# A change to a kernel

A Trainium2 kernel in raw Bass. Each change is traced through the code before it is run; then its result is given, and at the end why.

## The inputs

From the reference program:

~~~python
D_MODEL = 1024
BATCH = 1
SEQ = 1024
DEPTH = 1
DEC_BATCH = 8
DEC_SEQ = 1
PAST_LEN = 2048
PAGE_SIZE = 128
HEAD_DIM = 64
RET_WIDTH = D_MODEL // 2
RET_HEADS = RET_WIDTH // HEAD_DIM
NSA_WIDTH = D_MODEL - RET_WIDTH
NSA_HEADS = NSA_WIDTH // HEAD_DIM
NSA_KV_HEADS = 2
NSA_GROUP = NSA_HEADS // NSA_KV_HEADS
KV_WIDTH = NSA_KV_HEADS * HEAD_DIM
MIX_WIDTH = RET_WIDTH + NSA_WIDTH
N_BRANCH = 3
IN_SPLITS = (RET_WIDTH, RET_WIDTH, RET_WIDTH, RET_WIDTH, NSA_WIDTH,
             KV_WIDTH, KV_WIDTH, KV_WIDTH, KV_WIDTH, KV_WIDTH, KV_WIDTH,
             NSA_HEADS * N_BRANCH)
IN_WIDTH = 4 * RET_WIDTH + NSA_WIDTH + 6 * KV_WIDTH + NSA_HEADS * N_BRANCH
D_FF = 4 * D_MODEL
CMP_BLOCK = 64
CMP_HIDDEN = HEAD_DIM
N_SELECT = 16
WINDOW = 512
Q_BLOCK = 128
RET_CHUNK = 128
ROPE_BASE = 10000.0
EPS = 1e-6
NEG = -1e30
SCALE = HEAD_DIM ** -0.5
kernel_name = 'hymba_retnet_nsa_step'
~~~

The reference program's inputs, by name, type and shape:

~~~text
x_prompt: float32 [1, 1024, 1024]
x_sample: float32 [8, 1, 1024]
state_ret: float32 [1, 8, 8, 64, 64]
cache_cmp_k: float32 [1, 160, 128, 2, 64]
cache_cmp_v: float32 [1, 160, 128, 2, 64]
cache_sel_k: float32 [1, 160, 128, 2, 64]
cache_sel_v: float32 [1, 160, 128, 2, 64]
cache_win_k: float32 [1, 8, 512, 2, 64]
cache_win_v: float32 [1, 8, 512, 2, 64]
page_table: int32 [8, 16]
ln_pre_mix: float32 [1, 1024]
w_in: float32 [1, 1024, 3352]
ret_gn_w: float32 [1, 512]
cmp_pos_k: float32 [1, 64, 64]
cmp_w1_k: float32 [1, 64, 64, 64]
cmp_w2_k: float32 [1, 64, 64]
cmp_pos_v: float32 [1, 64, 64]
cmp_w1_v: float32 [1, 64, 64, 64]
cmp_w2_v: float32 [1, 64, 64]
w_o: float32 [1, 1024, 1024]
ln_post_mix: float32 [1, 1024]
ln_pre_ffn: float32 [1, 1024]
w_up: float32 [1, 1024, 4096]
w_down: float32 [1, 4096, 1024]
ln_post_ffn: float32 [1, 1024]
~~~

## The kernel

This version passes the check below. Parts that the changes do not touch are left out, as marked.

~~~python
import math
from contextlib import ExitStack
import numpy as np
import concourse.bass as bass
from concourse import mybir
ALU = mybir.AluOpType
ACT = mybir.ActivationFunctionType
AX = mybir.AxisListType
F32 = mybir.dt.float32
F32R = mybir.dt.float32r
BF16 = mybir.dt.bfloat16
I32 = mybir.dt.int32
P = 128
D_MODEL, SEQ, DEC = 1024, 1024, 8
HD = 64
RH, NH, G, R = 8, 8, 2, 4
PAST, PAGE, WIN = 2048, 128, 512
# ... lines 18 to 23 left out
TOK = SEQ + DEC
TN = TOK // 3
KT = D_MODEL // P
NB = SEQ // P
# ... lines 28 to 31 left out
ROWS = DEC * NH
CP = 40
_COLS = [("ident", P), ("perm", P), ("headmean", P), ("ones", P), ("causal", P), ("winlow", P),
         ("cos", TOK), ("sin", TOK), ("inner", RH * P), ("qdec", 4 * P), ("kdec", RH), ("cdec", 4),
         ("gamma", 4), ("cmpbias", NB * CP), ("cmpvalid", NB * CP),
# ... lines 37 to 46 left out
def constants():
# ... lines 48 to 63 left out
    pos = np.concatenate([np.arange(SEQ), np.full(DEC, PAST)]).astype(np.float32)
# ... lines 65 to 77 left out
    place = np.arange(CP)
    block = np.where(place % 32 < NB, 2 * (place % 32) + place // 32, SEQ)
# ... lines 80 to 83 left out
    own = row[:, None] // R == np.arange(DEC * G)[None, :]
# ... lines 85 to 89 left out
    put("headrows", row[:, None] // R == row[None, :] // R)
# ... lines 91 to 115 left out
class Memory:
    def __init__(self, nc):
# ... lines 118 to 154 left out
        self.kcpT = self.place("cmp_kT_prompt", [P, G, CP], F32, lo + 2048)
        self.vcs = self.place("cmp_v_decoded", [P, 4, P], F32, lo + 2400 - 32)
        self.vcp = self.place("cmp_v_prompt", [CP, P], F32, lo + 4416)
# ... lines 158 to 172 left out
    def __init__(self, ctx, m, ps, x_hi=None, x_lo=None):
        self.m, self.ps = m, ps
# ... lines 175 to 214 left out
def stage_prepare(nc, m, ps, io):
    with Stage(nc, "prep") as ctx:
# ... lines 217 to 230 left out
        def span(h):
            return (slice(0, 512), slice(512, 1024), slice(SEQ, TOK))[h]
# ... lines 233 to 250 left out
        def _(act):
            act.wait_ge(xs_loaded, 16)
            act.activation(junk[0:DEC, :], xs[:], ACT.Square, accum_out=sums[0:DEC, NB:NB + 1]).then_inc(squares, 1)
            for t in range(NB):
# ... lines 255 to 257 left out
                act.activation(junk[:], x[:, t, :], ACT.Square, accum_out=sums[:, t:t + 1]).then_inc(squares, 1)
# ... lines 259 to 309 left out
def stage_project(nc, m, ps, io):
    with Stage(nc, "proj") as ctx:
# ... lines 312 to 320 left out
        qd = m.place("ret_q_decayed", [P, SEQ], F32, o)
# ... lines 322 to 367 left out
        def _(pe):
            w.start(pe)
            pe.sem_inc(out_copied, 3)
            with pe.Fori(0, 4) as j:
# ... lines 372 to 386 left out
                pe.transpose(ps[0:DEC, 3, 0:P], kT[:, SEQ:TOK], m.c("ident"))
                pe.transpose(ps[0:DEC, 3, P:2 * P], vT[:, SEQ:TOK], m.c("ident")).then_inc(turned, 1)
# ... lines 389 to 401 left out
                def scores(i):
                    if i >= 2:
                        pe.wait_ge(scores_masked, j * 8 + (i - 1))
                    for h in range(2):
                        rows = slice(h * HD, (h + 1) * HD)
                        last = pe.matmul(ps[:, 3 - 2 * (i % 2) + h, 0:P], kT[rows, i * P:(i + 1) * P],
                                         qT[rows, i * P:(i + 1) * P], start=True, stop=True)
                    last.then_inc(scores_made, 1)
                pe.wait_ge(dec_state, j * 2 + 2)
                pe.wait_ge(w.bank_free, j * 12 + (3 + 12))
                scores(0)
                for b in range(DEC):
                    for h in range(2):
                        rows = slice(h * HD, (h + 1) * HD)
                        last = pe.matmul(ps[rows, 5, b:b + 1], s_new[rows, b, :], qT[rows, SEQ + b:SEQ + b + 1],
# ... lines 417 to 420 left out
                for i in range(NB):
                    if i + 1 < NB:
                        scores(i + 1)
# ... lines 424 to 436 left out
            for c in range(7):
# ... lines 438 to 443 left out
                pe.transpose(ps[0:DEC, 5, 0:P], tmpF[:, SEQ:TOK], m.c("ident")).then_inc(feat_turned, 1)
        @block.scalar
        def _(act):
# ... lines 447 to 450 left out
            with act.Fori(0, 4) as j:
# ... lines 452 to 469 left out
                for n, (cols, src) in enumerate(((slice(SEQ, TOK), ps[:, 5, 0:DEC]), (slice(0, 512), ps[:, 6, :]),
                                                 (slice(512, SEQ), ps[:, 7, :]))):
# ... lines 472 to 486 left out
        def _(dve):
# ... lines 488 to 491 left out
            with dve.Fori(0, 4) as j:
# ... lines 493 to 509 left out
                dve.tensor_tensor(qd[:].rearrange("p (b n) -> p b n", n=P), qT[:, 0:SEQ].rearrange("p (b n) -> p b n", n=P),
# ... lines 511 to 596 left out
def stage_decode(nc, m, ps, io):
    with Stage(nc, "dec") as ctx:
# ... lines 599 to 609 left out
        A = m.A
# ... lines 611 to 630 left out
        col = m.place("dec_columns", [ROWS, 16], F32, o + 2976)
# ... lines 632 to 713 left out
        def _(act):
            for n in range(5 * DEC):
# ... lines 716 to 719 left out
                if n == 3:
                    act.wait_ge(cmp_dve, 3)
                    act.activation(pc[:], pc[:], ACT.Exp, bias=col[:, 1:2], accum_out=col[:, 2:3]).then_inc(cmp_exp, 1)
# ... lines 723 to 725 left out
            act.activation(p[:, 0:PAST + 1], p[:, 0:PAST + 1], ACT.Exp, bias=col[:, 6:7], accum_out=col[:, 8:9]).then_inc(soft_exp, 1)
            act.wait_ge(soft_dve, 8)
            act.activation(p[:, PAST + 1:], p[:, PAST + 1:], ACT.Exp, bias=col[:, 7:8], accum_out=col[:, 9:10]).then_inc(soft_exp, 1)
# ... lines 729 to 734 left out
        def _(dve):
            dve.memset(qz[:], 0.0).then_inc(cleared, 1)
            for h in range(NH):
                src = m.nqT[(h % 2) * HD:(h % 2 + 1) * HD, h // 2, SEQ:TOK]
                dve.tensor_copy(qc[:, :, h], src).then_inc(q_ready, 1)
            dve.wait_ge(cleared, 1)
            for h in range(NH):
                g = h // R
                src = m.nqT[(h % 2) * HD:(h % 2 + 1) * HD, h // 2, SEQ:TOK]
                flat = qz[g * HD:(g + 1) * HD].rearrange("p b r -> p (b r)")
                dve.tensor_copy(flat[:, h:h + (ROWS + NH) * (DEC - 1) + 1:ROWS + NH], src).then_inc(q_ready, 1)
            for w, kd in enumerate((m.selkT, m.winkT)):
                for g in range(G):
                    dve.tensor_copy(knew[g * HD:(g + 1) * HD, w, :], kd[g * HD:(g + 1) * HD, g, SEQ:TOK]).then_inc(q_ready, 1)
# ... lines 749 to 754 left out
            step.done(dve.tensor_reduce(col[:, 0:1], pc[:], AX.X, ALU.max))
            step.fence(dve)
            step.done(dve.tensor_scalar(col[:, 1:2], col[:, 0:1], -1.0, None, ALU.mult))
            dve.wait_ge(cmp_exp, 1)
            dve.reciprocal(col[:, 3:4], col[:, 2:3]).then_inc(soft_dve, 1)
            dve.wait_ge(soft_dve, 1)
            step.done(dve.tensor_scalar(pc[:], pc[:], col[:, 3:4], None, ALU.mult))
# ... lines 762 to 764 left out
            step.done(dve.tensor_reduce(imp[:, 0, :].rearrange("p (h q) -> p h q", h=2),
                                        halves[:].rearrange("p (h b q g) -> p h q b g", h=2, b=4, g=G), AX.XY, ALU.add))
# ... lines 767 to 778 left out
            step.done(dve.tensor_reduce(imp[:, 2, :], gt[:], AX.X, ALU.add))
# ... lines 780 to 794 left out
            soft.done(dve.tensor_reduce(col[:, 4:5], p[:, 0:PAST + 1], AX.X, ALU.max))
            soft.fence(dve)
            soft.done(dve.tensor_scalar(col[:, 6:7], col[:, 4:5], -1.0, None, ALU.mult))
            soft.done(dve.tensor_reduce(col[:, 5:6], p[:, PAST + 1:], AX.X, ALU.max))
            soft.fence(dve)
            soft.done(dve.tensor_scalar(col[:, 7:8], col[:, 5:6], -1.0, None, ALU.mult))
            soft.done(dve.tensor_scalar(pc[:], pc[:], gates[:, 0:1], None, ALU.mult))
            for w, cols in enumerate((slice(0, PAST + 1), slice(PAST + 1, PAST + WIN + 2))):
                dve.wait_ge(soft_exp, w + 1)
                soft.done(dve.reciprocal(col[:, 10 + w:11 + w], col[:, 8 + w:9 + w]))
                soft.fence(dve)
                soft.done(dve.tensor_scalar(p[:, cols], p[:, cols], col[:, 10 + w:11 + w], gates[:, 1 + w:2 + w], ALU.mult, ALU.mult))
# ... lines 807 to 809 left out
            for h in range(NH):
                g = h // R
                dve.tensor_copy(m.mixT[(h % 2) * HD:(h % 2 + 1) * HD, 4 + h // 2, SEQ:TOK],
                                ps[g * HD:(g + 1) * HD, 4, h:ROWS:NH]).then_inc(placed, 1)
def stage_compress(nc, m, ps, io):
    with Stage(nc, "comp") as ctx:
# ... lines 816 to 831 left out
        A = m.A
# ... lines 833 to 840 left out
        bias = m.small[:, 32:34]
# ... lines 842 to 933 left out
        def _(act):
# ... lines 935 to 943 left out
            for n, (kv, r) in enumerate(rounds):
# ... lines 945 to 949 left out
                act.activation(xh[:, 0:w], ps[:, 4 + n % 2, 0:w], ACT.Identity, bias=bias[:, kv:kv + 1]).then_inc(hidden_in, 1)
# ... lines 951 to 967 left out
        def _(dve):
            for u in range(len(units)):
                j, t = units[u]
                cols = slice(t * TN, (t + 1) * TN)
                o = m.mixT[:, j, cols]
                dve.wait_ge(mean_made, u + 1)
                dve.tensor_tensor(o, o, ps[:, u % 2, 0:TN], ALU.subtract).then_inc(centered, 1)
                dve.tensor_scalar(m.mixT[:, 4 + j, cols], m.mixT[:, 4 + j, cols], m.lnT[:, 32 + j:33 + j], None, ALU.mult).then_inc(norm_dve, 1)
                dve.wait_ge(var_made, u + 1)
                dve.tensor_scalar(rs[u % 2][:], ps[:, 2 + u % 2, 0:TN], EPS, None, ALU.add).then_inc(var_in, 1)
                dve.wait_ge(root_done, u + 1)
                dve.reciprocal(rs[u % 2][:], rs[u % 2][:]).then_inc(norm_dve, 1)
                dve.wait_ge(norm_dve, 4 * u + 2)
                dve.tensor_tensor(o, o, rs[u % 2][:], ALU.mult).then_inc(norm_dve, 1)
                dve.wait_ge(norm_dve, 4 * u + 3)
                dve.tensor_tensor(o, o, m.mixT[:, 4 + j, cols], ALU.mult).then_inc(norm_dve, 1)
            for n, (kv, r) in enumerate(rounds):
                w = 128 if r else 144
                if r == 0:
                    dve.wait_ge(hidden_made, n + 1)
                    dve.tensor_copy(bias[:, kv:kv + 1], ps[:, 4 + n % 2, 144:145]).then_inc(bias_ready, 1)
                dve.wait_ge(hidden_in, n + 1)
                dve.tensor_tensor(uh[:, 0:w], xh[:, 0:w], xh[:, 0:w], ALU.mult).then_inc(gelu_dve, 1)
                dve.wait_ge(gelu_dve, 4 * n + 1)
                dve.tensor_scalar(uh[:, 0:w], uh[:, 0:w], 0.044715, 1.0, ALU.mult, ALU.add).then_inc(gelu_dve, 1)
                dve.wait_ge(gelu_dve, 4 * n + 2)
                dve.tensor_tensor(uh[:, 0:w], uh[:, 0:w], xh[:, 0:w], ALU.mult).then_inc(gelu_dve, 1)
                dve.wait_ge(tanh_done, n + 1)
                if n:
                    dve.wait_ge(second_made, n)
                dve.scalar_tensor_tensor(hid[:, 0:w], uh[:, 0:w], 1.0, xh[:, 0:w], ALU.add, ALU.mult).then_inc(gelu_dve, 1)
def stage_attend(nc, m, ps, io):
    with Stage(nc, "att") as ctx:
        s = ctx.semaphore
        casts, sel_scores, win_scores, maxima = s("casts"), s("sel_scores"), s("win_scores"), s("maxima")
        exps, coef, cmp_valid = s("exps"), s("coef"), s("cmp_valid")
        scaled_sel, scaled_rest = s("scaled_sel"), s("scaled_rest")
        k_hi, k_lo, q_hi, q_lo, half_out = s("k_hi"), s("k_lo"), s("q_hi"), s("q_lo"), s("half_out")
        turned, copied = s("turned"), [s("copied_act"), s("copied_dve")]
        cmp_turned, cmp_copied, out_made, out_copied = s("cmp_turned"), s("cmp_copied"), s("out_made"), s("out_copied")
        PW = SEQ + WIN + P + CP
        p = [m.place(f"att_p{i}", [P, PW], F32, m.ring + 6816 * i) for i in range(3)]
        pcm = [m.place(f"att_p_cmp{i}", [P, R, CP], F32, m.ring + 20448 + 640 * i) for i in range(2)]
        col = m.place("att_columns", [P, 3, 12], F32, m.ring + 21728)
        bias_bf = m.place("att_cmp_bias", [P, NB, CP], BF16, m.ring + 21888)
        q_split = [m.place(f"att_q_split{i}", [P, NH // 2, 2, P], F32R, m.A + 57344 + 4096 * i) for i in range(2)]
        half = m.place("att_out_half", [HD, 4, P], F32, m.A + 65536)
        tok = (NB + 1) * P * 4
        o = m.N + 8 * TOK * 4
        sel_hi = m.place("sel_kT_hi", [P, G, SEQ], F32R, o)
        win_hi = m.place("win_kT_hi", [P, G, SEQ], F32R, o + 4 * tok)
        sel_lo = m.place("sel_kT_lo", [P, G, TOK], F32R, m.N + 4 * TOK * 4)
        win_lo = m.place("win_kT_lo", [P, G, TOK], F32R, m.N + 6 * TOK * 4)
        pT = [m.place(f"att_pT{i}", [P, 13, R, P], F32, m.A + 26624 * i) for i in range(2)]
        pcT = [m.place(f"att_p_cmpT{i}", [CP, R, P], F32, m.A + 53248 + 2048 * i) for i in range(2)]
        steps = [(i, g, r) for i in range(NB) for g in range(G) for r in range(R)]
        KW = WIN // P + 1
        def window(i):
            return max(0, i - KW + 1), i + 1
        groups, first_group = [], []
        for k, (i, g, r) in enumerate(steps):
            n = i + 1 + min(i + 1, KW)
            first_group.append(len(groups))
            groups += [(k, a, min(a + 4, n)) for a in range(0, n, 4)]
        first_group.append(len(groups))
        def block_cols(i, a):
            return slice(a * P, (a + 1) * P) if a <= i else slice(SEQ + (a - i - 1) * P, SEQ + (a - i) * P)
        block = ctx.enter_context(nc.Block())
        def copy_groups(k, which):
            i, g, r = steps[k]
            for n in range(first_group[k], first_group[k + 1]):
                _, a, b = groups[n]
                if n % 2 == which:
                    yield n, pT[(k // R) % 2][:, a:b, r, :], ps[:, 4 + which, 0:(b - a) * P].rearrange("p (a n) -> p a n", n=P)
        @block.tensor
        def _(pe):
            def keys(bank, g, a, w, hi, lo, q):
                for n, k in enumerate((hi, lo)):
                    if w == P:
                        last = pe.matmul(ps[:, bank, 0:2 * P].rearrange("p (a n) -> p a n", n=P), q,
                                         k[:, g, a:a + P].unsqueeze(1).broadcast_to([P, 2, P]), start=(n == 0), stop=(n == 1))
# ... lines 1049 to 1055 stand in the diff
                if g == 0 and r == 0:
                    pe.wait_ge(q_lo, 2 * i + 2)
                if k:
                    pe.wait_ge(exps, 3 * k - 2)
                for a in range(0, (i + 1) * P, 512):
# ... lines 1061 to 1066 stand in the diff
                for a in range(lo, hi, 4):
                    keys(2 + (a - lo) // 4, g, a * P, min(hi - a, 4) * P, win_hi, win_lo, q)
                    if a == lo and i >= KW - 1:
                        pe.matmul(ps[:, 2, 0:P], m.ident_bf[:], m.winlow_bf[:], start=False, stop=True, skip_group_check=True)
                    if a + 4 >= hi:
                        at = hi - 1 - lo
                        pe.matmul(ps[:, 2 + at // 4, (at % 4) * P:(at % 4 + 1) * P], m.ident_bf[:], m.causal_bf[:],
                                  start=False, stop=True, skip_group_check=True)
                rows = slice((h % 2) * HD, (h % 2 + 1) * HD)
                pe.matmul(ps[:, 3, 256:256 + CP], m.nqT[rows, h // 2, i * P:(i + 1) * P], m.kcpT[rows, g, :],
                          start=(i < KW - 1), stop=True, skip_group_check=True)
                pe.matmul(ps[:, 3, 256:256 + CP], m.ident_bf[:], bias_bf[:, i, :], start=False, stop=True,
                          skip_group_check=True).then_inc(win_scores, 1)
            def turn(k):
                i, g, r = steps[k]
                pe.wait_ge(scaled_sel, k + 1)
                pe.wait_ge(scaled_rest, 2 * (k + 1))
                for n in range(first_group[k], first_group[k + 1]):
                    _, a, b = groups[n]
                    if n >= 2:
                        pe.wait_ge(copied[n % 2], n // 2)
                    for x in range(a, b):
                        last = pe.transpose(ps[:, 4 + n % 2, (x - a) * P:(x - a + 1) * P], p[k % 3][:, block_cols(i, x)], m.c("ident"))
                    last.then_inc(turned, 1)
                if r == R - 1:
                    grp = k // R
                    if grp >= 2:
                        pe.wait_ge(out_copied, 2 * (grp - 1))
                    for x in range(R):
                        last = pe.transpose(ps[0:CP, 6 + grp % 2, x * P:(x + 1) * P], pcm[grp % 2][:, x, :], m.c("ident"))
                    last.then_inc(cmp_turned, 1)
            def output(grp):
                i, g, _ = steps[grp * R]
                n = i + 1 + min(i + 1, KW)
                lo, _ = window(i)
                last_group = first_group[(grp + 1) * R] - 1
                for x in (last_group - 1, last_group):
                    if x >= 0:
                        pe.wait_ge(copied[x % 2], x // 2 + 1)
                pe.wait_ge(cmp_copied, grp + 1)
                rows = slice(g * HD, (g + 1) * HD)
                out = [ps[e * HD:(e + 1) * HD, 6 + grp % 2, :] for e in range(2)]
                pe.matmul(out[1], m.vcp[:, rows], pcT[grp % 2][:], start=True, stop=False)
                for x in range(n):
                    v = m.sv_tok[:, x, rows] if x <= i else m.wv_tok[:, lo + x - i - 1, rows]
                    last = pe.matmul(out[x % 2], v, pT[grp % 2][:, x, :, :], start=(x == 0), stop=(x >= n - 2))
                last.then_inc(out_made, 1)
            pe.wait_ge(casts, 1)
# ... lines 1115 to 1123 stand in the diff
        @block.scalar
        def _(act):
            def split_q(i):
                for e in range(2):
                    rows = slice(e * HD, (e + 1) * HD)
                    act.activation(q_split[i % 2][rows, :, e, :], m.nqT[rows, :, i * P:(i + 1) * P], ACT.Copy).then_inc(q_hi, 1)
            act.activation(sel_hi[:], m.selkT[:, :, 0:SEQ], ACT.Copy).then_inc(k_hi, 1)
            act.activation(win_hi[:], m.winkT[:, :, 0:SEQ], ACT.Copy).then_inc(k_hi, 1)
            split_q(0)
            for k in range(len(steps) + 2):
                if k < len(steps):
                    i, g, r = steps[k]
                    grp = k // R
                    if k >= 3:
                        act.wait_ge(turned, first_group[k - 2])
                    if k >= 2 * R and r == 0:
                        act.wait_ge(cmp_turned, grp - 1)
                    c = col[:, k % 3, :]
                    act.wait_ge(maxima, 3 * k + 1)
# ... lines 1143 to 1154 stand in the diff
                    t = k - 2
                    for n, dst, src in copy_groups(t, 0):
                        act.wait_ge(turned, n + 1)
                        if t % R == 0 and t // R >= 2:
                            act.wait_ge(out_made, t // R - 1)
                        act.activation(dst, src, ACT.Copy).then_inc(copied[0], 1)
                    if t % R == R - 1:
# ... lines 1162 to 1167 stand in the diff
                for e in range(2):
                    rows, other = slice(e * HD, (e + 1) * HD), slice((1 - e) * HD, (2 - e) * HD)
                    dve.wait_ge(q_hi, 2 * i + e + 1)
                    dve.tensor_tensor(q_split[i % 2][other, :, e, :], m.nqT[rows, :, i * P:(i + 1) * P],
                                      q_split[i % 2][rows, :, e, :].bitcast(F32), ALU.subtract).then_inc(q_lo, 1)
            def add_halves(grp):
                i, g, _ = steps[grp * R]
                dve.wait_ge(out_made, grp + 1)
                if grp:
                    dve.wait_ge(out_copied, 2 * grp)
                dve.tensor_copy(half[:], ps[HD:P, 6 + grp % 2, :].rearrange("p (a n) -> p a n", n=P)).then_inc(half_out, 1)
                dve.wait_ge(half_out, grp + 1)
                for e in range(2):
                    dve.tensor_tensor(m.mixT[e * HD:(e + 1) * HD, 4 + 2 * g:6 + 2 * g, i * P:(i + 1) * P],
                                      ps[0:HD, 6 + grp % 2, :].rearrange("p (a e n) -> p e a n", e=2, n=P)[:, e],
                                      half[:].rearrange("p (a e) n -> p e a n", e=2)[:, e], ALU.add).then_inc(out_copied, 1)
            dve.tensor_copy(bias_bf[:], m.c("cmpbias").rearrange("p (a n) -> p a n", n=CP)).then_inc(casts, 1)
            for n, (k, hi, lo) in enumerate(((m.selkT, sel_hi, sel_lo), (m.winkT, win_hi, win_lo))):
                dve.wait_ge(k_hi, n + 1)
                dve.tensor_tensor(lo[:, :, 0:SEQ], k[:, :, 0:SEQ], hi[:].bitcast(F32), ALU.subtract).then_inc(k_lo, 1)
            split_q(0)
            for k in range(len(steps) + 2):
                if k < len(steps):
                    i, g, r = steps[k]
                    c = col[:, k % 3, :]
                    dve.wait_ge(sel_scores, k + 1)
                    if k >= 3:
# ... lines 1195 to 1203 stand in the diff
                    h = g * R + r
                    c = col[:, t % 3, :]
                    dve.wait_ge(exps, 3 * (t + 1))
                    dve.reciprocal(c[:, 6:9], c[:, 3:6]).then_inc(coef, 1)
                    dve.wait_ge(coef, 2 * t + 1)
                    dve.tensor_tensor(c[:, 9:12], c[:, 6:9], m.gate_tok[:, i, 3 * h:3 * h + 3], ALU.mult).then_inc(coef, 1)
                    dve.wait_ge(coef, 2 * t + 2)
                    w = (i + 1) * P
                    dve.tensor_scalar(p[t % 3][:, 0:w], p[t % 3][:, 0:w], c[:, 10:11], None, ALU.mult).then_inc(scaled_sel, 1)
                if k % 8 == 3 and k // 8 + 1 < NB:
                    split_q(k // 8 + 1)
                if k >= 2:
                    t = k - 2
                    for n, dst, src in copy_groups(t, 1):
                        dve.wait_ge(turned, n + 1)
# ... lines 1219 to 1224 stand in the diff
        @block.gpsimd
        def _(pool):
            for k, (i, g, r) in enumerate(steps):
                c = col[:, k % 3, :]
                pool.wait_ge(coef, 2 * k + 2)
                w = min(i + 1, KW) * P
                pool.tensor_scalar(p[k % 3][:, SEQ:SEQ + w], p[k % 3][:, SEQ:SEQ + w], c[:, 11:12], None, ALU.mult).then_inc(scaled_rest, 1)
                pc = pcm[(k // R) % 2][:, r, :]
                pool.tensor_tensor(pc, pc, m.c("cmpvalid")[:, i * CP:(i + 1) * CP], ALU.mult).then_inc(cmp_valid, 1)
                pool.wait_ge(cmp_valid, k + 1)
                pool.tensor_scalar(pc, pc, c[:, 9:10], None, ALU.mult).then_inc(scaled_rest, 1)
def rstd_tiles(m, ps, bank, acc, rep, sums_in, spread, mean_in, root, ready):
    def pe_part(pe):
        for t in range(3):
            sums_in(pe, t)
            pe.matmul(ps[:, bank + t, 0:TN], m.c("ones"), acc[:, t * TN:(t + 1) * TN], start=True, stop=True).then_inc(spread, 1)
    def dve_part(dve):
        for t in range(3):
            dve.wait_ge(spread, t + 1)
            dve.tensor_scalar(rep[:, t * TN:(t + 1) * TN], ps[:, bank + t, 0:TN], 1.0 / D_MODEL, EPS, ALU.mult,
                              ALU.add).then_inc(mean_in, 1)
        for t in range(3):
            dve.wait_ge(root, t + 1)
            dve.reciprocal(rep[:, t * TN:(t + 1) * TN], rep[:, t * TN:(t + 1) * TN]).then_inc(ready, 1)
    def act_part(act):
        for t in range(3):
            act.wait_ge(mean_in, t + 1)
            act.activation(rep[:, t * TN:(t + 1) * TN], rep[:, t * TN:(t + 1) * TN], ACT.Sqrt).then_inc(root, 1)
    return pe_part, act_part, dve_part
def stage_mix(nc, m, ps, io, h_rows):
    with Stage(nc, "mix") as ctx:
        s = ctx.semaphore
        w = Stream(ctx, m, ps)
        mix_hi, mix_lo = s("mix_hi"), s("mix_lo")
        x_loaded, xs_loaded = s("x_loaded"), s("xs_loaded")
        squared, summed = s("squared"), s("summed")
        spread1, mean1, root1, ready1 = s("spread1"), s("mean1"), s("root1"), s("ready1")
        spread2, mean2, root2, ready2 = s("spread2"), s("mean2"), s("root2"), s("ready2")
        x_turned, normed, h_ready, h_squared, h_summed = s("x_turned"), s("normed"), s("h_ready"), s("h_squared"), s("h_summed")
        scaled, n_hi, n_lo, h_stored = s("scaled"), s("n_hi"), s("n_lo"), s("h_stored")
        hT = m.place("mixed_then_h", [P, KT, TOK], F32, m.M)
        x = m.place("x_rows_again", [P, NB, D_MODEL], F32, m.N)
        xs = m.place("x_decoded_again", [DEC, D_MODEL], F32, m.N + 32768)
        o = m.N + 36864
        acc = m.place("square_sums", [P, TOK], F32, o)
        rep = m.place("rstd_everywhere", [P, TOK], F32, o + 4128)
        sq = [m.place(f"squares{i}", [P, TN], F32, o + 8256 + 1376 * i) for i in range(3)]
        acc2 = m.place("h_square_sums", [P, TOK], F32, o + 12384)
        tmp = [m.place(f"normed_h{i}", [P, 512], F32, o + 16512 + 2048 * i) for i in range(2)]
        nrm = [m.place(f"h_normed{i}", [P, TOK], F32, m.N + 4128 * i) for i in range(3)]
        src = io["w_o"][0].rearrange("(kt p) n -> p kt n", p=P)
        units = [(kt, h) for h in range(3) for kt in range(KT)]
        CH = KT
        def span(h):
            return (slice(0, 512), slice(512, 1024), slice(SEQ, TOK))[h]
        pe_rstd1, act_rstd1, dve_rstd1 = rstd_tiles(m, ps, 3, acc, rep, lambda pe, t: pe.wait_ge(summed, 3 * KT + 3),
                                                    spread1, mean1, root1, ready1)
        pe_rstd2, act_rstd2, dve_rstd2 = rstd_tiles(m, ps, 3, acc2, rep, lambda pe, t: pe.wait_ge(h_summed, len(units)),
                                                    spread2, mean2, root2, ready2)
        def add_h(dve, u):
            kt, h = units[u]
            cols = span(h)
            dve.wait_ge(h_squared, u + 1)
            if u:
                dve.wait_ge(h_summed, u)
            dve.tensor_tensor(acc2[:, cols], acc2[:, cols], tmp[u % 2][:, 0:cols.stop - cols.start], ALU.add).then_inc(h_summed, 1)
        block = ctx.enter_context(nc.Block())
        @block.sync
        def _(sp):
            sp.dma_start(x[:], io["x_prompt"][0].rearrange("(t p) d -> p t d", p=P)).then_inc(x_loaded, 16)
            sp.dma_start(xs[:], io["x_sample"][:, 0, :]).then_inc(xs_loaded, 16)
            with sp.Fori(0, CH // 2) as i:
                for t in range(2):
                    w.load(sp, i * 2 + t, t, src[:, :, bass.ds(i * (2 * P) + t * P, P)])
            for kt in range(KT):
                sp.wait_ge(h_ready, 2 * KT + kt + 1)
                sp.dma_start(h_rows[:, kt], hT[:, kt, :]).then_inc(h_stored, 16)
            sp.wait_ge(h_stored, 16 * KT)
        @block.tensor
        def _(pe):
# ... lines 1305 to 1496 left out
def stage_out(nc, m, ps, io, h_rows):
    with Stage(nc, "out") as ctx:
# ... lines 1499 to 1559 left out
        def _(pe):
            pe_rstd(pe)
            for u, (b, c) in enumerate(units):
# ... lines 1563 to 1565 left out
                cols = slice(b * P, (b + 1) * P) if b < NB else slice(SEQ, TOK)
# ... lines 1567 to 1574 left out
        ps = ctx.enter_context(nc.psum_tensor("psum", [P, 8, 512], F32))
# ... lines 1576 to 1587 left out
_ROWS_P, _ROWS_S = (1, 1, SEQ, G, HD), (1, DEC, 1, G, HD)
_OUTS = [("y_prompt", (1, SEQ, D_MODEL)), ("y_sample", (DEC, 1, D_MODEL)),
# ... lines 1590 to 1614 left out
~~~

## The check

Each version is built for the chip and then run in the instruction-level simulator with its race detector on. The run must end, and the outputs must be finite and agree with the reference within bounds. A version can fail by a data race, a semaphore race, a deadlock, NaN or inf, wrong values, a read of memory that it has not written, or a refusal by the build. The simulator fills memory that was never written with NaN and refuses most reads of bytes that still belong to an earlier tile.

## Change 1, to the kernel above

~~~diff
--- before.py
+++ after.py
@@ -1049,7 +1049,7 @@
                     else:
                         last = pe.matmul(ps[:, bank, 0:w], q, k[:, g, a:a + w], start=(n == 0), stop=(n == 1))
                 return last
-            def scores(k):
+            def sel_keys(k):
                 i, g, r = steps[k]
                 h = g * R + r
                 q = q_split[i % 2][:, h // 2, h % 2, :]
@@ -1061,6 +1061,10 @@
                     keys(a // 512, g, a, min(512, (i + 1) * P - a), sel_hi, sel_lo, q)
                 pe.matmul(ps[:, i // 4, (i % 4) * P:(i % 4 + 1) * P], m.ident_bf[:], m.causal_bf[:], start=False, stop=True,
                           skip_group_check=True).then_inc(sel_scores, 1)
+            def other_keys(k):
+                i, g, r = steps[k]
+                h = g * R + r
+                q = q_split[i % 2][:, h // 2, h % 2, :]
                 if k:
                     pe.wait_ge(exps, 3 * k)
                 lo, hi = window(i)
@@ -1115,9 +1119,11 @@
             pe.wait_ge(k_lo, 2)
             for k in range(len(steps) + 2):
                 if k < len(steps):
-                    scores(k)
+                    sel_keys(k)
                 if k >= 2:
                     turn(k - 2)
+                if k < len(steps):
+                    other_keys(k)
                 if k % R == 3 and k > R:
                     output(k // R - 1)
             output(len(steps) // R - 1)
@@ -1143,12 +1149,6 @@
                     w = (i + 1) * P
                     act.activation(p[k % 3][:, 0:w], ps[:, 0:2, :].rearrange("p a n -> p (a n)")[:, 0:w], ACT.Exp,
                                    bias=c[:, 1:2], accum_out=c[:, 4:5]).then_inc(exps, 1)
-                    act.wait_ge(maxima, 3 * k + 3)
-                    w = min(i + 1, KW) * P
-                    act.activation(p[k % 3][:, SEQ:SEQ + w], ps[:, 2:4, :].rearrange("p a n -> p (a n)")[:, 0:w], ACT.Exp,
-                                   bias=c[:, 2:3], accum_out=c[:, 5:6]).then_inc(exps, 1)
-                    act.activation(pcm[grp % 2][:, r, :], ps[:, 3, 256:256 + CP], ACT.Exp, bias=c[:, 0:1],
-                                   accum_out=c[:, 3:4]).then_inc(exps, 1)
                 if k % 8 == 2 and k // 8 + 1 < NB:
                     split_q(k // 8 + 1)
                 if k >= 2:
@@ -1162,6 +1162,14 @@
                         grp = t // R
                         act.wait_ge(cmp_turned, grp + 1)
                         act.activation(pcT[grp % 2][:], ps[0:CP, 6 + grp % 2, :].rearrange("p (a n) -> p a n", n=P), ACT.Copy).then_inc(cmp_copied, 1)
+                if k < len(steps):
+                    grp = k // R
+                    act.wait_ge(maxima, 3 * k + 3)
+                    w = min(i + 1, KW) * P
+                    act.activation(p[k % 3][:, SEQ:SEQ + w], ps[:, 2:4, :].rearrange("p a n -> p (a n)")[:, 0:w], ACT.Exp,
+                                   bias=c[:, 2:3], accum_out=c[:, 5:6]).then_inc(exps, 1)
+                    act.activation(pcm[grp % 2][:, r, :], ps[:, 3, 256:256 + CP], ACT.Exp, bias=c[:, 0:1],
+                                   accum_out=c[:, 3:4]).then_inc(exps, 1)
         @block.vector
         def _(dve):
             def split_q(i):
@@ -1195,9 +1203,6 @@
                         dve.wait_ge(scaled_sel, k - 2)
                         dve.wait_ge(scaled_rest, 2 * (k - 2))
                     dve.tensor_reduce(c[:, 1:2], ps[:, 0:2, :].rearrange("p a n -> p (a n)")[:, 0:(i + 1) * P], AX.X, ALU.max, negate=True).then_inc(maxima, 1)
-                    dve.wait_ge(win_scores, k + 1)
-                    dve.tensor_reduce(c[:, 2:3], ps[:, 2:4, :].rearrange("p a n -> p (a n)")[:, 0:min(i + 1, KW) * P], AX.X, ALU.max, negate=True).then_inc(maxima, 1)
-                    dve.tensor_reduce(c[:, 0:1], ps[:, 3, 256:256 + CP], AX.X, ALU.max, negate=True).then_inc(maxima, 1)
                 if 1 <= k <= len(steps):
                     t = k - 1
                     i, g, r = steps[t]
@@ -1219,6 +1224,12 @@
                         if t % R == 0 and t // R >= 2:
                             dve.wait_ge(out_made, t // R - 1)
                         dve.tensor_copy(dst, src).then_inc(copied[1], 1)
+                if k < len(steps):
+                    i, g, r = steps[k]
+                    c = col[:, k % 3, :]
+                    dve.wait_ge(win_scores, k + 1)
+                    dve.tensor_reduce(c[:, 2:3], ps[:, 2:4, :].rearrange("p a n -> p (a n)")[:, 0:min(i + 1, KW) * P], AX.X, ALU.max, negate=True).then_inc(maxima, 1)
+                    dve.tensor_reduce(c[:, 0:1], ps[:, 3, 256:256 + CP], AX.X, ALU.max, negate=True).then_inc(maxima, 1)
                 if k % R == 0 and k > R:
                     add_halves(k // R - 2)
             add_halves(len(steps) // R - 1)
~~~

### Trace

1. Hunks in order.
   - PE: `scores(k)` becomes `sel_keys(k)` (banks 0-1, `sel_scores`, waits `q_lo` and `exps >= 3*k-2`) and `other_keys(k)` (banks 2-3, `win_scores`, waits `exps >= 3*k`). `other_keys` gets its own `i, g, r`, `h`, `q`.
   - PE loop: `sel_keys(k)`, `turn(k-2)` (banks 4-5, sometimes 6-7), `other_keys(k)`, `output`.
   - ACT: the wait `maxima >= 3*k+3` and the window and compressed exps leave the head and go after the copies of step k-2. `grp` is set again.
   - DVE: `win_scores >= k+1` and the two reduces on banks 2-3 move after the copies of step k-2 and before `add_halves`. `i, g, r, c` are set again.
   - Pool is untouched.

2. Names. On ACT, the moved block uses `i`, `r`, `c`, `grp`, `w`. The block for t = k-2 rebinds `t`, `n`, `dst`, `src`, `grp`; `copy_groups` and `split_q` have their own scopes. `i`, `r`, `c` therefore still belong to `steps[k]`, and `grp = k // R` is restored. On DVE the t = k-1 block rebinds `i, g, r, c`, and the moved block resets them with `i, g, r = steps[k]` and `c = col[:, k % 3, :]`. In `other_keys`, `rows` needs `h`, `keys` needs `q`, and both are defined. No stale name is left.

3. Semaphore counts. `exps` is incremented on ACT alone, still as selected, window, compressed: after head k it is 3k+1, after the tail 3k+3. `maxima` is incremented on DVE alone: 3k+1 after the selected maximum, 3k+3 after the other two. Waits 3k-2, 3k, 3k+1, 3k+3 and DVE's `exps >= 3 * (t + 1)` keep their meaning, and no foreign increment can meet them.

4. Does it deadlock at the first trips?
   - k=0: PE passes `casts` and `k_lo >= 2`, waits `q_lo >= 2`, writes bank 0, has no turn, then does `other_keys(0)` without an `exps` wait. DVE raises `maxima` to 1, skips the k-1 and k-2 blocks, waits `win_scores >= 1`, ends at `maxima` 3. ACT reaches `exps` 1, then 3.
   - k=1: PE needs `exps >= 1`, then `exps >= 3`. DVE needs `sel_scores >= 2`, writes `maxima` 4, then t=0 waits `exps >= 3`, which ACT's tail 0 supplies. It scales, then waits `win_scores >= 2`.
   - k=2: PE issues `sel_keys(2)` on `exps >= 4` (ACT head 1), then `turn(0)` needs `scaled_sel >= 1` (DVE at k=1) and `scaled_rest >= 2` (Pool after `coef >= 2`, also DVE at k=1). For i=0, n=2, so one group, n=0. ACT does head 2, `split_q(1)`, copies group 0; only then does it wait `maxima >= 9`. DVE does t=1 on `exps >= 6`, then waits `win_scores >= 3`; PE gets there after `turn(0)`. Progress is complete.

5. Middle trip: can `turn(k-2)` block `other_keys(k)` while a copier waits for `other_keys(k)`? For i=7 a step has n = 8+5 = 13, hence four groups. The later groups wait `copied[n % 2] >= n // 2`, partly on copies of the same turn. ACT makes its copies after head k, which needs `maxima >= 3k+1`, which needs `sel_scores >= k+1`, issued before the turn. DVE makes its copies after t = k-1, which needs `exps >= 3k`; that is the tail of ACT's iteration k-1, needing `maxima >= 3k` and `win_scores >= k` from `other_keys(k-1)`. Neither copy needs anything of `other_keys(k)`, because the moved waits on `maxima >= 3k+3` and `win_scores >= k+1` stand below the copies on both engines. The cycle does not exist.

6. Remaining waits in the group handovers.
   - `turn` with r=3 of group grp runs at k=4grp+5 and wants `out_copied >= 2*(grp-1)`, which `add_halves(grp-2)` supplies at DVE iteration 4grp.
   - That call wants `out_made >= grp-1`, from `output(grp-2)` at PE iteration 4grp-1. At 4grp DVE has just passed `win_scores >= k+1`, whose matmuls come one PE iteration later still.
   - Copies at t=4m want `out_made >= m-1`, from `output(m-2)` at k=4m-1, ahead of k=4m+2.
   - `output(grp)` at k=4grp+7 needs copies and `cmp_copied` of k=4grp+5, finished within that iteration.
   - DVE's `split_q` at k%8==3 needs `q_hi` from ACT at k%8==2, and `sel_keys` at the next multiple of 8 waits for `q_lo`. Each points backwards.

7. PSUM banks 2-3. Could `other_keys(k)` overwrite unread scores of k-1? `exps >= 3k` counts both tail exps of k-1, and those waited `maxima >= 3k`, so both readers have finished. Could ACT and DVE read bank 3 together? ACT's tail waits `maxima >= 3k+3`, after both DVE reduces. Banks 0-1: `exps >= 3k-2` follows the selected exp of k-1, itself after DVE's maximum. Banks 4 and 5: each has one copier, and each PE rewrite waits that copier's count. The Trainium skill's PSUM page says any two engines on the same bank and quadrant at once collide; each bank here has a semaphore between its users.

8. Accumulation bits. The same page says a starting matmul clears bits over its bank in the quadrants it writes. Transposes now run between the selected and window groups, but on banks 4-7. The selected group's mask matmul, its last write to banks 0-1, is issued before the turn. Inside `other_keys` the order is unchanged: for i>=4 the window keys start bank 3 and the compressed scores use `start=(i < KW - 1)` = False on cleared columns 256 to 295; for i<4 they start bank 3 themselves.

9. SBUF. The window exp writes `p[k % 3]`, whose earlier step is k-3; the wait `turned >= first_group[k - 2]` remains in the head and covers `turn(k-3)`. Meanwhile PE reads `p[(k-2) % 3]`, another buffer. `pcm[grp % 2]` keeps `cmp_turned >= grp - 1` in the head at r=0. Columns `c[:, 0:1]` and `c[:, 2:3]` are rewritten after the head's `scaled_sel` and `scaled_rest` waits for step k-3, and ACT's use of the old biases lies below the `exps` counts DVE has already waited for. `q_split` of block i-1 is rewritten by ACT at k=8i+2, after `maxima` of later steps, which follow `win_scores` of step 8i-1. All pairs remain ordered.

10. Last trips, 64 steps. At k=64 PE only turns 62; DVE's t=63 waits `exps >= 192`, given by ACT's tail at k=63; the moved blocks are skipped by `if k < len(steps)`. At k=65 `turn(63)` finds `scaled_sel` 64 and `scaled_rest` 128. The final `output(15)` and the closing `add_halves` calls read counts already reachable. Moved operands are unchanged in engine, shape and memory, so legality does not change.

11. Weighing. The riskiest spot is `other_keys(k)` behind `turn(k-2)`, which would hang if a copier waited first for window scores; `act.wait_ge(maxima, 3 * k + 3)` and `dve.wait_ge(win_scores, k + 1)` both sit after the copies, and `pe.wait_ge(exps, 3 * k)` guards banks 2-3. No fault was found on the printed lines, and the forecast is a pass.

Verdict before the run: it passes the check (chance of passing: 95 in 100).

### Result

The version passed the check.

## Why change 1 passed

A near version read memory that it had not written, or went out of bounds:

~~~text
RuntimeError: Attempt to read data for sbuf tensor att_p_cmp1_9075 (id: 91) accessed memory that's potentially conflicting with
  - wlo1_61 (line 161, 
~~~

From that version to this one:

~~~diff
--- before.py
+++ after.py
@@ -1164,4 +1164,5 @@
                         act.activation(pcT[grp % 2][:], ps[0:CP, 6 + grp % 2, :].rearrange("p (a n) -> p a n", n=P), ACT.Copy).then_inc(cmp_copied, 1)
                 if k < len(steps):
+                    grp = k // R
                     act.wait_ge(maxima, 3 * k + 3)
                     w = min(i + 1, KW) * P
~~~

The change moves the compressed exp on ACT below the block for `t = k - 2`. That block executes `grp = t // R` whenever `t % R == R - 1`, and the moved line writes `pcm[grp % 2][:, r, :]`. Here `grp = k // R` at the top of the moved block sets the name back to step k before the write.

The near version differs only by lacking that line. First trip by hand: at k=5, t=3, so `grp` becomes 0 while `k // R` is 1. The exp would then write `pcm[0][:, 1, :]`. Pool at k=5 reads `pcm[(k // R) % 2][:, r, :]`, which is `pcm[1][:, 1, :]`, and nothing has written it. The message names `att_p_cmp1`, the second buffer, and bytes that may still be those of `wlo1`, which fits. The message does not print the reader; likely it is Pool's `pool.tensor_tensor(pc, pc, ...)`. No semaphore could stop this, since `exps` is raised whichever buffer is written.

The deciding rule is Python name binding in the printed code; the check's rule on another tile's bytes turns the slip into a refusal. The removed head copy needed no reset, because it stood before the rebinding. The order of waits holds as well: both copiers wait for the selected scores of step k, which the PE issues before the turn, and copy before they wait for its window scores.

The trace in hindsight. Step 2 decided it: it saw that the `t = k-2` block rebinds `grp` and closed that with `grp = k // R`, the very line the near version lacks. The ranking in step 11 put a hang behind `turn(k-2)` first, whereas the near version broke on the buffer index; steps 4 and 5 had closed the hang with lines that stand. The pass settles, for the simulator, that no deadlock, reported race or stale read arises from the move. It settles nothing about bank collisions on the chip, which step 7 argued from the semaphores; a chip was not run. No step rested on left-out lines.

To carry over. When a block moves below other code in the same Python loop body, check each name it uses for a rebinding in between, here `grp`, and run the first trip where the two values differ.
